# A change to a kernel

A Trainium2 kernel in raw Bass. Each change is traced through the code before it is run; then its result is given, and at the end why.

## The inputs

From the reference program:

~~~python
D_MODEL = 1024
BATCH = 1
SEQ = 1024
DEPTH = 2
GRID_W = 64
CTX_LEN = 256
N_EVEN = (DEPTH + 1) // 2
N_ODD = DEPTH // 2
EPS = 1e-6
CHUNK = 128
A_WIDTH = D_MODEL // 2
A_GROUPS = 4
A_GROUP_W = A_WIDTH // A_GROUPS
B_WIDTH = D_MODEL // 2
B_CH = 16
B_GROUPS = B_WIDTH // B_CH
B_STATE = 64
EVEN_IN = 3 * A_WIDTH + 2 * B_WIDTH
EVEN_MIX = A_WIDTH + B_WIDTH
HEAD_DIM = 128
N_Q = D_MODEL // HEAD_DIM
N_KV = 2
Q_PER_KV = N_Q // N_KV
C_WIDTH = N_Q * HEAD_DIM
KV_WIDTH = N_KV * HEAD_DIM
ODD_IN = 2 * C_WIDTH + 2 * KV_WIDTH
Q_BLOCK = 128
ROPE_THETA = 10000.0
ROPE_PAIRS = HEAD_DIM // 4
kernel_name = "hybrid_gmlp_s5_gqa_prefix_trunk"
~~~

The reference program's inputs, by name, type and shape:

~~~text
x: float32 [1, 1024, 1024]
c: float32 [1, 1024]
ctx: float32 [1, 256, 1024]
c_ctx: float32 [1024]
norm_g: float32 [2, 1024]
w_mod: float32 [2, 1024, 3072]
b_mod: float32 [2, 3072]
we_in: float32 [1, 1024, 2560]
we_out: float32 [1, 1024, 1024]
gm_v_g: float32 [1, 512]
gm_w_s: float32 [1, 4, 128, 128]
gm_b_s: float32 [1, 4, 128]
s5_lam_re: float32 [1, 2, 32, 64]
s5_lam_im: float32 [1, 2, 32, 64]
s5_log_dt: float32 [1, 2, 32]
s5_b_re: float32 [1, 2, 32, 64, 16]
s5_b_im: float32 [1, 2, 32, 64, 16]
s5_c_re: float32 [1, 2, 32, 16, 64]
s5_c_im: float32 [1, 2, 32, 16, 64]
s5_d: float32 [1, 512]
s5_w_glu: float32 [1, 512, 512]
s5_b_glu: float32 [1, 512]
wo_in: float32 [1, 1024, 2560]
wo_out: float32 [1, 1024, 1024]
q_norm_g: float32 [1, 128]
k_norm_g: float32 [1, 128]
final_g: float32 [1024]
~~~

## The kernel

This version passes the check below. Parts that the changes do not touch are left out, as marked.

~~~python
import math
from contextlib import ExitStack
import numpy as np
from concourse import mybir
F32 = mybir.dt.float32
F32R = mybir.dt.float32r
I32 = mybir.dt.int32
ACT = mybir.ActivationFunctionType
ALU = mybir.AluOpType
AX = mybir.AxisListType
P = 128
D = 1024
KT = D // P
NCTX, SEQ = 256, 1024
TOK = NCTX + SEQ
CT, LT = NCTX // P, SEQ // P
TT = CT + LT
EPS = 1e-6
# ... lines 19 to 21 left out
G = 32
HC = 16
NS = 64
# ... lines 25 to 30 left out
SLOT = 4096
NSLOT = 3
QC = 256
# ... lines 34 to 42 stand in the diff
            return es.enter_context(nc.sbuf_tensor(name, [P, n], dt))
        def sem(name):
            return es.enter_context(nc.semaphore(name))
        bop_d = nc.dram_tensor("bop_scratch", (2, P, 2, 16, P), F32, kind="Internal").ap()
        ct_d = nc.dram_tensor("cop_t_scratch", (4, P, 3, 8, P), F32, kind="Internal").ap()
        gate_d = nc.dram_tensor("gate_scratch", (LT, NKV, P, HPK, P), F32, kind="Internal").ap()
        x1_d = nc.dram_tensor("x1_scratch", (SEQ, D), F32, kind="Internal").ap()
        def region(name, n, *layouts):
            got = []
            for i, parts in enumerate(layouts):
# ... lines 53 to 65 left out
        RC, c_lo, Vh, ot_hi_c = region("region_c", 10240, [("c_lo", 0, 10240)], [("v_hi", 0, 2560), ("ot_hi_c", 6144, 3072)])
# ... lines 67 to 70 left out
        shared = sb("shared", 3072)
        ident = sb("ident", P)
        small = sb("small", 336)
        L8 = sb("lam8", P)
        rt = sb("rec_tmp", P)
        ps = es.enter_context(nc.psum_tensor("ps", [P, 8, 512], F32))
# ... lines 77 to 85 left out
        NCOL = 84
        colv = sm(NCOL)
# ... lines 88 to 96 left out
        epsc, onec = sm(1), sm(1)
# ... lines 98 to 114 left out
        Kraw = RB[:, 0:2560].rearrange("p (t f) -> p t f", f=256)
        gst = RB[:, 0:1024].rearrange("p (a n) -> p a n", a=2)
# ... lines 117 to 126 stand in the diff
        Yl = RC[:, 0:4096].rearrange("p (g s c) -> p g s c", s=CH, c=HC)
        Yc = RC[:, 4096:8192].rearrange("p (g s c) -> p g s c", s=CH, c=HC)
        hperm = RC[:, 8192:10240].rearrange("p (k t) -> p k t", t=NCTX)
        mixT = RC[:, :].rearrange("p (k t) -> p k t", t=TOK)
        qTh, qTl = (q.rearrange("p (i h q) -> p i h q", i=2, q=P) for q in (qTh, qTl))
        nm = nm.rearrange("p (i n) -> p i n", i=2)
        PF = [RC[:, a:a + 512] for a in (2560, 9216, 9728)] + [gst[:, 0], gst[:, 1]]
        Vl, Vh = (q.rearrange("p (t f) -> p t f", f=256) for q in (Vl, Vh))
        psum_p = RC[:, 3072:4096].rearrange("p (i n) -> p i n", i=2)
        GR = RC[:, 4096:4608]
        gbuf = RC[:, 5120:6144].rearrange("p (i n) -> p i n", i=2)
        OTh = [(ot_hi_a[:, D * t:D * t + D] if t < 5 else ot_hi_c[:, D * (t - 5):D * (t - 4)]).rearrange("p (h q) -> p h q", q=P)
               for t in range(LT)]
        fjunk = RC[:, 0:1024]
        zt = RA[:, 5120:7168].rearrange("p (a n) -> p a n", a=8)
        braw = RD[:, 0:1024].rearrange("p (r g h) -> p r g h", r=2, h=HC)
        cltmp = RD[:, 0:576].rearrange("p (g k o) -> p g k o", g=4, o=HC)
        BB = RD[:, 1024:2048].rearrange("p (r g h) -> p r g h", r=2, h=HC)
        Cx = RD[:, 2048:3072].rearrange("p (r g h) -> p r g h", r=2, h=HC)
# ... lines 146 to 161 left out
        shc = cutter(shared, 3072)
        lamr, lami, ldt = shc(G), shc(G), shc(G)
        s5t = [shc(G) for _ in range(24)]
        ki, kj = shc(G).bitcast(I32), shc(G).bitcast(I32)
        LP = shc(9 * 64).rearrange("p (k r g) -> p k r g", r=2, g=G)
        LPc = shc(9 * 64).rearrange("p (k r g) -> p k r g", r=2, g=G)
        LPb = shc(8 * 64).rearrange("p (k r g) -> p k r g", r=2, g=G)
        gtb = shared[:, 0:2048].rearrange("p (c f) -> p c f", c=2)
        wsT = shared[:, 2048:2560].rearrange("p (g q) -> p g q", g=4)
        bsb = shared[:, 2560:3072]
        fgb = shared[:, 1024:2048]
        qjunk = shared[:, 2304:2560]
        qss, qms, qrs = (shared[:, 2048 + 84 * i:2132 + 84 * i] for i in range(3))
        s_ld_const, s_ld_par, s_ld_b, s_ld_v, s_ld_ws, s_ld_bs = (
# ... lines 176 to 193 stand in the diff
            sem("vn_ok"), sem("vg_ok"), sem("bl_ok"), sem("bl_tr"), sem("bl_ev"), sem("cl_ok"))
        s_cop_out, s_k_mm, s_k_ev, s_t_in, s_t_out, s_par_dead = (
            sem("cop_out"), sem("k_mm"), sem("k_ev"), sem("t_in"), sem("t_out"), sem("par_dead"))
        s_hperm_ok, s_xs_mm, s_xs_eva, s_xs_evd, s_ws_tr, s_ws_ev = (
            sem("hperm_ok"), sem("xs_mm"), sem("xs_eva"), sem("xs_evd"), sem("ws_tr"), sem("ws_ev"))
        s_u_tr, s_u_ev, s_b_mm, s_b_evf, s_b_evb, s_gt_tr = (
            sem("u_tr"), sem("u_ev"), sem("b_mm"), sem("b_evf"), sem("b_evb"), sem("gt_tr"))
        s_gt_ev, s_rec, s_rec_ok, s_f_mm, s_f_ev, s_ga_ok = (
            sem("gt_ev"), sem("rec"), sem("rec_ok"), sem("f_mm"), sem("f_ev"), sem("ga_ok"))
        s_gm_mm, s_gm_ok, s_hn_f, s_hn_b, s_c_mm, s_c_ev = (
            sem("gm_mm"), sem("gm_ok"), sem("hn_f"), sem("hn_b"), sem("c_mm"), sem("c_ev"))
        s_y1_tr, s_y1_eva, s_y1_evd, s_y2_tr, s_y2_eva, s_y2_evd = (
            sem("y1_tr"), sem("y1_eva"), sem("y1_evd"), sem("y2_tr"), sem("y2_eva"), sem("y2_evd"))
        s_glu_mm, s_glu_sg, s_glu_ok, s_o_mm, s_o_t = (
            sem("glu_mm"), sem("glu_sg"), sem("glu_ok"), sem("o_mm"), sem("o_t"))
        s_o_ok, s_kv_mm, s_kv_ev, s_q_mm, s_q_ev, s_g_mm = (
            sem("o_ok"), sem("kv_mm"), sem("kv_ev"), sem("q_mm"), sem("q_ev"), sem("g_mm"))
        s_g_ev, s_k_ok, s_q_ok, s_kt_tr, s_kt_hi, s_kt_lo = (
            sem("g_ev"), sem("k_ok"), sem("q_ok"), sem("kt_tr"), sem("kt_hi"), sem("kt_lo"))
        s_hd_sq, s_hd_rt, s_ones = (
            sem("hd_sq"), sem("hd_rt"), sem("ones"))
        s_a_qT, s_a_qh, s_a_ql, s_a_mx, s_a_max, s_a_nt, s_a_nm = (
            sem("a_qT"), sem("a_qh"), sem("a_ql"), sem("a_mx"), sem("a_max"), sem("a_nt"), sem("a_nm"))
        s_a_ri, s_a_rt = sem("a_ri"), sem("a_rt")
        s_v_hi, s_v_lo, s_a_ph, s_a_pld, s_a_plp = (
            sem("v_hi"), sem("v_lo"), sem("a_ph"), sem("a_pld"), sem("a_plp"))
        s_a_s, s_a_p, s_a_sum, s_a_sm, s_a_gr, s_a_pv, s_a_o = (
            sem("a_s"), sem("a_p"), sem("a_sum"), sem("a_sm"), sem("a_gr"), sem("a_pv"), sem("a_o"))
        s_z_mm, s_z_t, s_z_ok, s_fin_sq, s_fin_rt, s_fin_g = (
            sem("z_mm"), sem("z_t"), sem("z_ok"), sem("fin_sq"), sem("fin_rt"), sem("fin_g"))
        s_bop_out = [sem(f"bop_out{i}") for i in range(2)]
        ld_x = [sem(f"ld_x{i}") for i in range(5)]
        w_in = [sem(f"w_in{i}") for i in range(NSLOT)]
        M = [("mod0", b) for b in range(6)] + [("mod1", b) for b in range(6)]
# ... lines 228 to 233 left out
        uses = [u for u, _ in early] + late
        slots = [i for _, i in early] + [2 - i % NSLOT for i in range(len(late))]
        place = {u: (slots[i], slots[:i].count(slots[i])) for i, u in enumerate(uses)}
        before = {u: ([None] + [w for w in uses[:i] if place[w][0] == place[u][0]])[-1] for i, u in enumerate(uses)}
        done_when = {M[m]: (s_mod_tr, m + 1) for m in range(12)}
        done_when |= {("v", 0): (s_v_mm, TT), ("xs", 0): (s_xs_mm, CH + 2), ("u", 0): (s_f_mm, 12), ("ga", 0): (s_f_mm, 24),
                      ("gb", 0): (s_f_mm, 36), ("glu", 0): (s_glu_mm, 12)}
        done_when |= {("bop", b): (s_b_mm, 16 * (b + 1)) for b in range(2)}
# ... lines 242 to 245 left out
        source = {"v": (we_in, W), "xs": (we_in, 3 * W), "u": (we_in, 0), "ga": (we_in, 2 * W), "gb": (we_in, 4 * W),
                  "mod0": (w_mod[0:1], 0), "mod1": (w_mod[1:2], 0), "out0": (we_out, 0), "out1": (wo_out, 0),
                  "kv": (wo_in, D), "q": (wo_in, 0), "gate": (wo_in, D + 512)}
# ... lines 249 to 253 left out
        def slot_raw(u):
            return slot(u)[:, 0:SLOT // 2].rearrange("p (k n) -> p k n", n=QC)
# ... lines 256 to 265 stand in the diff
            return (s_a_plp, n) if m % TT in on_pool else (s_a_pld, m + 1 - n)
        block = es.enter_context(nc.Block())
        @block.sync
        def _(sp):
            def ring_load(kind, b):
                u = (kind, b)
                if before[u]:
                    sp.wait_ge(*done_when[before[u]])
                dst = slot(u)
                if kind == "bop":
                    if b == 0:
                        sp.wait_ge(s_bop_out[0], 16 * 8)
                        sp.wait_ge(s_bop_out[1], 16 * 8)
                    src = bop_d[b].rearrange("p r g m -> p (r g m)")
                elif kind == "ct":
                    if b == 0:
                        sp.wait_ge(s_cop_out, 16 * 16)
                        sp.wait_ge(s_t_out, 16 * 4)
                    dst, src = dst[:, 0:3072], ct_d[b].rearrange("p r g m -> p (r g m)")
                elif kind == "glu":
                    dst = dst[:, 0:2048].rearrange("p (k n) -> p k n", n=512)
                    src = s5_w_glu[0].rearrange("(k p) n -> p k n", p=P)
                elif u in splits:
                    wt, a = source[kind]
                    dst = slot_raw(u)
                    src = wt[0][:, a + QC * b:a + QC * b + QC].rearrange("(k p) n -> p k n", p=P)
                else:
                    wt, a = source[kind]
                    dst = dst.rearrange("p (k n) -> p k n", n=512)
                    src = wt[0][:, a + 512 * b:a + 512 * b + 512].rearrange("(k p) n -> p k n", p=P)
                sp.dma_start(dst, src).then_inc(w_in[place[u][0]], 16)
            def token_loads(dst, name):
                sp.dma_start(dst[:, 0:CT, :], ctx_in[0].rearrange("(t p) f -> p t f", p=P)).then_inc(name[0], 16)
# ... lines 299 to 313 stand in the diff
            sp.wait_ge(s_h_tr, 24)
            sp.dma_start(dskip[0:HC].rearrange("p g h -> p (g h)"), s5_d.broadcast_to([HC, W])).then_inc(s_ld_ws, 16)
            sp.dma_start(wsraw, gm_w_s[0].rearrange("g p q -> p g q")).then_inc(s_ld_ws, 16)
            def cop_out(half):
                sp.wait_ge(s_cl_ok, half + 1)
                for q in range(2):
                    for r in range(2):
                        for d in range(2):
                            rows, k0 = slice(d * NS, (d + 1) * NS), 1 - d
                            sp.dma_start(ct_d[2 * half + q, rows, r].rearrange("p g (s o) -> p g s o", o=HC),
                                         CL[rows, r, 8 * q:8 * q + 8, k0:k0 + CH, :]).then_inc(s_cop_out, 16)
            def t_in(half):
                sp.wait_ge(s_k_ev, 4 * (half + 1))
                gs = slice(16 * half, 16 * half + 16)
                for s in range(CH):
                    rows = slice(HC * s, HC * s + HC)
                    sp.dma_start(Tsb[rows, gs, HC * s:P].rearrange("p g (k o) -> p g k o", o=HC),
                                 Kt[0:HC, :, 0:CH - s, :]).then_inc(s_t_in, 16)
                    if s:
                        sp.dma_start(Tsb[rows, gs, 0:HC * s].rearrange("p g (k o) -> p g k o", o=HC),
                                     Kt[32:32 + HC, :, 7 - s:7, :]).then_inc(s_t_in, 16)
            def t_out(half):
                sp.wait_ge(s_t_in, 16 * 15 * (half + 1))
                for q in range(2):
# ... lines 338 to 359 stand in the diff
            sp.dma_start(bsb, gm_b_s[0].rearrange("g (o q) -> o (g q)", o=1).broadcast_to([P, 512])).then_inc(s_ld_bs, 16)
            for u in uses[uses.index(("u", 0)):uses.index(("out0", 1)) + 1]:
                ring_load(*u)
            sp.wait_ge(s_y2_tr, 12)
            token_loads(x1, ld_x)
            ring_load("out0", 2)
# ... lines 366 to 368 left out
            sp.dma_start(L8[:], q_norm_g.broadcast_to([P, HD])).then_inc(s_ld_gain, 16)
            sp.dma_start(rt[:], k_norm_g.broadcast_to([P, HD])).then_inc(s_ld_gain, 16)
            ring_load("out0", 3)
            ring_load("kv", 0)
            ring_load("kv", 1)
# ... lines 374 to 379 left out
            for j in range(2 * NH):
                h, half = divmod(j, 2)
                sp.wait_ge(s_g_ev, j + 1)
                sp.dma_start(gate_d[4 * half:4 * half + 4, h // HPK, :, h % HPK, :].rearrange("b p q -> p b q"),
                             gst[:, half].rearrange("p (b q) -> p b q", q=P)).then_inc(s_gate_out[half], 16)
                if j % 4 == 3:
                    ring_load(*uses[uses.index(("gate", 3)) + j // 4])
            for half in range(2):
                sp.wait_ge(s_gate_out[half], 16 * NH)
            for i in range(2 * LT):
# ... lines 390 to 392 left out
                if i == 0:
                    sp.wait_ge(s_q_ok, 4 * LT)
                    sp.wait_ge(s_gt_ev, 6)
                    sp.dma_start(fgb, final_g.rearrange("(o f) -> o f", o=1).broadcast_to([P, D])).then_inc(s_ld_fin, 16)
# ... lines 397 to 406 left out
        def _(pool):
            g = nc.gpsimd
            n = [0]
            def step(ins):
                n[0] += 1
                ins.then_inc(s_pchain, 1)
                pool.wait_ge(s_pchain, n[0])
            pool.wait_ge(s_rs0, 1)
            for t in range(1, TT, 2):
                g.tensor_scalar(X[:, t], X[:, t], rstd[:, t:t + 1], None, ALU.mult).then_inc(s_xnp, 1)
            pool.wait_ge(s_par_ok, 1)
# ... lines 418 to 501 left out
        @block.scalar
        def _(act):
# ... lines 504 to 521 stand in the diff
                a.activation(junk, Xt, ACT.Square, accum_out=ssq[:, t:t + 1]).then_inc(done, 1)
            def weights_round(u):
                act.wait_ge(w_in[place[u][0]], 16 * (place[u][1] + 1))
                copy(slot_parts(u)[0], slot_raw(u)).then_inc(s_w_hi, 1)
            def mod_row(m):
                act.wait_ge(s_mod_mm, m + 1)
                copy(slot(M[m])[0:2, 0:512], ps[0:2, 6, :]).then_inc(s_mod_row, 1)
            def bop_evac(j):
# ... lines 530 to 532 left out
                copy(bstage[:, j % 2], ps[:, j % 4, :]).then_inc(s_bl_ev, 1)
            def between_tiles(work):
                for kind, i in work:
                    if kind == "rows":
                        mod_row(i)
# ... lines 538 to 544 stand in the diff
                squares(X[:, t], RB[:, 0:D], t, s_sq)
                if t == 5:
                    mod_row(0)
            act.wait_ge(s_sq, TT)
            a.activation(rstd, ssq, ACT.Sqrt, bias=epsc, scale=1.0 / D).then_inc(s_rt0, 1)
            mod_row(1)
            act.wait_ge(s_rs0, 1)
            for t in range(0, TT, 2):
                a.activation(X[:, t], X[:, t], ACT.Copy, scale=rstd[:, t:t + 1]).then_inc(s_xna, 1)
            for q, (t0, nt) in enumerate(CHUNKS):
                for k in range(KT):
                    j = KT * q + k
                    act.wait_ge(s_h_tr, j + 1)
                    copy(hT0[:, k, t0:t0 + nt], ps[:, j % 4, 0:nt]).then_inc(s_h_ev, 1)
                if q < 2:
                    mod_row(q + 2)
            act.wait_ge(s_mod_ok, 1)
            act.wait_ge(s_h_ev, 24)
            for q, (t0, nt) in enumerate(CHUNKS):
# ... lines 564 to 567 left out
            for t in range(TT):
                act.wait_ge(s_v_mm, t + 1)
                copy(vt[:, t], ps[:, 4 + t % 2, :]).then_inc(s_v_ev, 1)
                between_tiles(after_v.get(t, ()))
            act.wait_ge(s_h_evd, 12)
            act.wait_ge(s_bop_out[0], 16 * 8)
            act.wait_ge(s_bop_out[1], 16 * 8)
            copy(hperm.rearrange("p k (s n) -> p k s n", s=CH),
                 hT0[:, :, 0:NCTX].rearrange("p k (n s) -> p k s n", s=CH)).then_inc(s_hperm_ok, 1)
# ... lines 577 to 586 stand in the diff
                m = min(3, G - 3 * j)
                act.wait_ge(s_u_tr, j + 1)
                copy(U[:, 3 * j:3 * j + m, :].rearrange("p g n -> p (g n)"), ps[:, j % 4, 0:m * NCH]).then_inc(s_u_ev, 1)
# ... lines 590 to 592 left out
            for j in range(32):
                q, r = divmod(j, 2)
                act.wait_ge(s_b_mm, j + 1)
                copy(H[0:NS, 1:NCH + 1, r, 2 * q:2 * q + 2].rearrange("p n g -> p g n"),
                     ps[0:NS, j % 4, 0:2 * NCH].rearrange("p (g n) -> p g n", n=NCH)).then_inc(s_b_evf, 1)
# ... lines 598 to 601 left out
            for part in range(3):
                for fb in range(FB):
                    for q, (t0, nt) in enumerate(CHUNKS):
# ... lines 605 to 611 left out
            for r in range(2):
                mod_row(10 + r)
                copy(Hn[0:NS, r], H[0:NS, 0:NCH, r, :].rearrange("p n g -> p g n")).then_inc(s_hn_f, 1)
# ... lines 615 to 652 left out
            def x1_norms(q, tiles):
                act.wait_ge(s_rs0, q + 1)
                for t in tiles:
                    if t == 3:
                        act.wait_ge(s_x1[0], 16)
                    a.activation(xn[t], x1[:, t], ACT.Copy, scale=rstd[:, t:t + 1]).then_inc(s_xna, 1)
            for q, (t0, nt) in enumerate(CHUNKS):
# ... lines 660 to 663 left out
                cols = slice(t0 // P, (t0 + nt) // P)
                a.activation(rstd[:, cols], ssq[:, cols], ACT.Sqrt, bias=epsc, scale=1.0 / D).then_inc(s_rt1, 1)
# ... lines 666 to 676 left out
            def head_root(c0, n, seen):
                act.wait_ge(s_hd_sq, seen)
                a.activation(qrs[:, c0:c0 + n], qss[:, c0:c0 + n], ACT.Sqrt, bias=epsc, scale=1.0 / HD).then_inc(s_hd_rt, 1)
# ... lines 680 to 727 left out
            for m in range(TT * 2 * LT):
# ... lines 729 to 734 left out
                if m == 3:
                    for half in range(2):
                        act.wait_ge(s_gate_out[half], 16 * NH)
# ... lines 738 to 749 left out
            for t in range(LT):
# ... lines 751 to 753 left out
                a.activation(rstd[:, t:t + 1], ssq[:, t:t + 1], ACT.Sqrt, bias=epsc, scale=1.0 / D).then_inc(s_fin_rt, 1)
        @block.vector
        def _(dve):
            v = nc.vector
            n = [0]
            def step(ins):
                n[0] += 1
                ins.then_inc(s_chain, 1)
                dve.wait_ge(s_chain, n[0])
            def tt(o, a, b, op):
                step(v.tensor_tensor(o, a, b, op))
            def ts(o, a, s1, op1, s2=None, op2=ALU.bypass):
                step(v.tensor_scalar(o, a, s1, s2, op1, op2))
            def cp(o, a):
                step(v.tensor_copy(o, a))
            def refined(ss, m, rr):
                step(v.reciprocal(rr, rr))
                tt(ss, rr, rr, ALU.mult)
                tt(ss, ss, m, ALU.mult)
                ts(ss, ss, -0.5, ALU.mult, 1.5, ALU.add)
                tt(rr, rr, ss, ALU.mult)
            def row_rstd(c):
                ts(msq[:, c], ssq[:, c], 1.0 / D, ALU.mult, EPS, ALU.add)
# ... lines 777 to 791 stand in the diff
                ts(t4, xin, -87.0, ALU.max, 88.0, ALU.min)
                ts(ki, t4, 1.0 / math.log(2.0), ALU.mult)
                cp(kf, ki)
# ... lines 795 to 803 left out
                cp(ki, kf)
# ... lines 805 to 807 left out
            exp_(dt, ldt)
            tt(xe, lamr, dt, ALU.mult)
            exp_(mg, xe)
            tt(th, lami, dt, ALU.mult)
            ts(ki, th, 2.0 / math.pi, ALU.mult)
            cp(kf, ki)
            cp(rr, th)
# ... lines 815 to 818 left out
            ts(s_, r2, 1.0 / 362880, ALU.mult, -1.0 / 5040, ALU.add)
            for q in (1.0 / 120, -1.0 / 6, 1.0):
# ... lines 821 to 826 stand in the diff
                ts(c_, c_, q, ALU.add)
            ts(kj, ki, 1, ALU.bitwise_and)
            cp(odd, kj)
# ... lines 830 to 836 left out
            for o, add in ((sn, 0.0), (cn, 1.0)):
                ts(kf, kf, add, ALU.add)
                cp(ki, kf)
                ts(kj, ki, 1, ALU.logical_shift_right, 1, ALU.bitwise_and)
                cp(sg, kj)
                ts(sg, sg, -2.0, ALU.mult, 1.0, ALU.add)
# ... lines 843 to 851 stand in the diff
            step(v.reciprocal(den, den))
            ts(t3, lr, -1.0, ALU.add)
            tt(t1, t3, lamr, ALU.mult)
            tt(t2, li, lami, ALU.mult)
            tt(t1, t1, t2, ALU.add)
            tt(fr, t1, den, ALU.mult)
            tt(t1, li, lamr, ALU.mult)
            tt(t2, t3, lami, ALU.mult)
            tt(t1, t1, t2, ALU.subtract)
            tt(fi, t1, den, ALU.mult)
            step(v.memset(LP[:, 0, 0], 1.0))
            step(v.memset(LP[:, 0, 1], 0.0))
            cp(LP[:, 1, 0], lr)
            cp(LP[:, 1, 1], li)
            for m in (1, 2, 4):
                A = [LP[:, 1:m + 1, r] for r in range(2)]
                M = [LP[:, m, r].unsqueeze(1).broadcast_to([P, m, G]) for r in range(2)]
                O = [LP[:, m + 1:2 * m + 1, r] for r in range(2)]
                tmp = ctmp[:, 0:m * G].rearrange("p (m g) -> p m g", g=G)
                tt(O[0], A[0], M[0], ALU.mult)
                tt(tmp, A[1], M[1], ALU.mult)
                tt(O[0], O[0], tmp, ALU.subtract)
                tt(O[1], A[0], M[1], ALU.mult)
                tt(tmp, A[1], M[0], ALU.mult)
                tt(O[1], O[1], tmp, ALU.add)
            fwd, bwd = slice(0, NS), slice(NS, P)
            cp(LPc[fwd], LP[fwd])
            cp(LPc[bwd], LP[bwd, ::-1])
            cp(LPb[fwd], LP[fwd, 7::-1])
            cp(LPb[bwd], LP[bwd, 0:8])
            cp(L8[:, 0:32], LP[:, 8, 0])
# ... lines 883 to 889 stand in the diff
            tt(tmp, braw[:, 1], F[1], ALU.mult)
            tt(BB[:, 0], BB[:, 0], tmp, ALU.subtract)
# ... lines 892 to 901 stand in the diff
                v.tensor_tensor(modc[l][:, b0:b1], ps[:, 7, 64 * l + 2 * b0:64 * l + 2 * b1].rearrange("p (b c) -> p b c", c=2),
                                bmod[l][:, b0:b1].unsqueeze(2).broadcast_to([P, b1 - b0, 2]), ALU.add).then_inc(s_mod_ev, 1)
                dve.wait_ge(s_mod_ev, {4: 1, 6: 2, 10: 3, 12: 4}[k])
            def make_a(l):
                ts(hA[l], modc[l][:, 8:16], 1.0, ALU.add)
                v.tensor_tensor(hA[l], hA[l], ng[l].unsqueeze(2).broadcast_to([P, KT, 2]), ALU.mult).then_inc(s_mod_ok, 1)
                dve.wait_ge(s_mod_ok, l + 1)
            mod_evac(0, 4, 0, 16)
            make_a(0)
            dve.wait_ge(s_h_ev, 24)
            for q, (t0, nt) in enumerate(CHUNKS):
# ... lines 913 to 916 left out
            def build_cl(half):
                if half:
# ... lines 919 to 933 left out
                dve.wait_ge(s_cl_ok, half + 1)
            def k_evac(half):
                dve.wait_ge(s_ld_ws, 16 * 2)
                if half:
                    dve.wait_ge(s_t_in, 16 * 15)
                for q in range(4):
                    dve.wait_ge(s_k_mm, 4 * half + q + 1)
                    g4 = slice(4 * q, 4 * q + 4)
                    a4 = slice(16 * half + 4 * q, 16 * half + 4 * q + 4)
                    bk = ps[:, q, :].rearrange("p (g k o) -> p g k o", k=CH, o=HC)
                    cp(Kt[32:32 + HC, g4, 0:7], bk[32:32 + HC, :, 0:7])
                    cp(Kt[0:HC, g4], bk[0:HC])
                    tt(ddtmp[0:HC], ident[0:HC, 0:HC].unsqueeze(1).broadcast_to([HC, 4, HC]), dskip[0:HC, a4, :], ALU.mult)
                    v.tensor_tensor(Kt[0:HC, g4, 0], Kt[0:HC, g4, 0], ddtmp[0:HC], ALU.add).then_inc(s_k_ev, 1)
                    dve.wait_ge(s_k_ev, 4 * half + q + 1)
# ... lines 949 to 966 stand in the diff
                for q in range(4):
                    v.tensor_copy(Yc[0:CCH, :, 4 * j + q, :],
                                  ps[32 * q:32 * q + 32, 4 + j, :].rearrange("p (g c) -> p g c", c=HC)).then_inc(s_xs_evd, 1)
            mod_evac(1, 10, 0, 16)
# ... lines 971 to 1007 left out
            for r in range(2):
                v.tensor_copy(Hn[NS:P, r, :, 0:CCH], H[NS:P, CCH - 1::-1, r, :].rearrange("p n g -> p g n")).then_inc(s_hn_b, 1)
                v.tensor_copy(Hn[NS:P, r, :, CCH:NCH], H[NS:P, NCH - 1:CCH - 1:-1, r, :].rearrange("p n g -> p g n")).then_inc(s_hn_b, 1)
# ... lines 1011 to 1038 left out
            def x1_rstd(c):
                row_rstd(c)
                v.tensor_copy(small[:, 299:300], small[:, 0:1]).then_inc(s_rs0, 1)
# ... lines 1042 to 1095 left out
            def head_rstd(b, c0, n):
                cols = slice(c0, c0 + n)
# ... lines 1098 to 1108 left out
            for j in range(4 * LT):
# ... lines 1110 to 1117 left out
                if j == LT - 1:
                    for k in range(6):
# ... lines 1120 to 1122 left out
                        cols = slice(512 * q_, 512 * q_ + nt)
# ... lines 1124 to 1185 left out
            for j in range(4 * LT + 1):
# ... lines 1187 to 1192 left out
                if j > 3 * LT:
                    t = j - 3 * LT - 1
                    dve.wait_ge(s_fin_rt, t + 1)
                    row_rstd(slice(t, t + 1))
# ... lines 1197 to 1199 left out
        def _(pe):
# ... lines 1201 to 1203 left out
                pe.wait_ge(w_in[place[u][0]], 16 * (place[u][1] + 1))
                return u
# ... lines 1206 to 1222 stand in the diff
                    pe.wait_ge(s_mod_row, m)
                for k in range(KT):
                    last = te.matmul(ps[0:2, 6, :], cond[:, k], slot_kn(u)[:, k], start=k == 0, stop=k == KT - 1)
                last.then_inc(s_mod_mm, 1)
            def mod_cols(m):
                l, b = divmod(m, 6)
                pe.wait_ge(s_mod_row, m + 1)
                if m in (4, 6, 10):
                    pe.wait_ge(s_mod_ev, {4: 1, 6: 2, 10: 3}[m])
                for f in range(4):
                    o = 64 * l + 2 * (4 * b + f)
# ... lines 1234 to 1240 stand in the diff
                    j = KT * q + k
                    if j >= 4:
                        readers(j - 4)
                    for t in range(nt // P):
                        if k == 0:
                            pe.wait_ge(*x_ok(t0 // P + t))
                        last = tr(ps[:, j % 4, t * P:t * P + P], Xr[t0 // P + t][:, P * k:P * k + P])
                    last.then_inc(tr_done, 1)
            def h0_readers(j):
                pe.wait_ge(s_h_ev, j + 1)
            def x0_ok(t):
                return (s_xnp, (t + 1) // 2) if t % 2 else (s_xna, t // 2 + 1)
            def x1_ok(t):
                if t >= 3 and t % 2:
                    return s_xna, TT // 2 + (t - 1) // 2
# ... lines 1256 to 1266 left out
            pe.wait_ge(s_h_ev, 24)
            def token_major(u, bank, lhs, signal):
                for k in range(KT):
                    last = te.matmul(ps[:, bank, :], lhs(k), slot_kn(u)[:, k], start=k == 0, stop=k == KT - 1)
                last.then_inc(signal, 1)
            def lags(half):
                pe.wait_ge(s_cl_ok, half + 1)
                if half:
                    pe.wait_ge(s_k_ev, 4)
                    pe.wait_ge(s_bl_ev, 16)
                for q in range(4):
                    for m in range(4):
                        gl, g = 4 * q + m, 16 * half + 4 * q + m
                        base = P * m
                        for r in range(2):
                            te.matmul(ps[0:HC, q, base:base + HC], BB[:, r, g], Cx[:, r, g], start=r == 0, stop=r == 1)
                        for d in range(2):
                            rows, o = slice(d * NS, (d + 1) * NS), base + (HC if d == 0 else 0)
                            for r in range(2):
                                last = te.matmul(ps[32 * d:32 * d + HC, q, o:o + 7 * HC], BB[rows, r, g],
                                                 CL[rows, r, gl, 1:8].rearrange("p k o -> p (k o)"), start=r == 0, stop=r == 1)
                    last.then_inc(s_k_mm, 1)
            def bop_transposes(j):
                q, r = divmod(j, 2)
                pe.wait_ge(s_bl_ok, q // 2 + 1)
                if j >= 4:
                    pe.wait_ge(s_bl_ev, j - 3)
                else:
                    pe.wait_ge(s_k_ev, j + 1)
                for m in range(4):
                    last = tr(ps[:, j % 4, P * m:P * m + P], BL[:, r, 4 * q + m].rearrange("p s h -> p (s h)"))
                last.then_inc(s_bl_tr, 1)
            def between_tiles(work):
                for kind, i in work:
                    if kind == "rows":
                        mod_rows(i)
                    if kind == "cols":
                        mod_cols(i)
                    if kind == "lags":
                        lags(i)
# ... lines 1307 to 1313 stand in the diff
                    pe.wait_ge(s_h_eva, {0: 4, 2: 8, 6: 12}[t])
                    pe.wait_ge(s_h_evd, {0: 4, 2: 8, 6: 12}[t])
# ... lines 1316 to 1318 left out
                between_tiles(after_v.get(t, ()))
            u = arrived("xs", 0)
            pe.wait_ge(s_v_ev, TT)
            for s in range(CH):
                if s >= 2:
                    pe.wait_ge(s_xs_eva, s - 1)
                token_major(u, 4 + s % 2, lambda k: hT0[:, k, NCTX + s:TOK:CH], s_xs_mm)
                between_tiles(after_xs.get(s, ()))
            pe.wait_ge(s_hperm_ok, 1)
# ... lines 1328 to 1333 stand in the diff
                last = tr(ps[:, 5, P * g:P * g + P], wsraw[:, g])
            last.then_inc(s_ws_tr, 1)
            pe.wait_ge(s_k_ev, 8)
            for j in range(11):
                if j >= 4:
                    pe.wait_ge(s_u_ev, j - 3)
                for m in range(min(3, G - 3 * j)):
                    g = 3 * j + m
                    tr(ps[:, j % 4, NCH * m:NCH * m + CCH], Yc[0:CCH, g].rearrange("p s c -> p (s c)"))
                    last = tr(ps[:, j % 4, NCH * m + CCH:NCH * (m + 1)], Yl[:, g].rearrange("p s c -> p (s c)"))
                last.then_inc(s_u_tr, 1)
            pe.wait_ge(s_u_ev, 11)
            for j in range(32):
                q, r = divmod(j, 2)
                u = arrived("bop", q // 8)
# ... lines 1349 to 1363 left out
            pe.wait_ge(s_mod_ev, 3)
# ... lines 1365 to 1396 left out
            pe.wait_ge(s_mod_ev, 4)
# ... lines 1398 to 1409 left out
            pe.wait_ge(s_mod_ok, 2)
# ... lines 1411 to 1529 left out
            def max_rows(i):
                pe.wait_ge(s_a_max, HPK * (i + 1))
                tr(ps[0:HPK, 2, 256:256 + P], smax[:, i % 2]).then_inc(s_a_nt, 1)
# ... lines 1533 to 1572 left out
            for j in range(2 * NH):
                h, half = divmod(j, 2)
# ... lines 1575 to 1578 left out
                fs, cols = slice(P * (h % 2), P * (h % 2) + P), slice(NCTX + 512 * half, NCTX + 512 * half + 512)
# ... lines 1580 to 1623 left out
_ROPE = (np.arange(SEQ)[:, None] // 64, np.arange(SEQ)[:, None] % 64)
def kernel(**inputs):
# ... lines 1626 to 1629 left out
    def declare(name, a):
        arrays[name] = a
        args.append(nc.dram_tensor(name, a.shape, mybir.dt.from_np(a.dtype), kind="ExternalInput").ap())
# ... lines 1633 to 1640 stand in the diff
    declare("rope_cos", np.cos(ang).astype(np.float32))
    declare("rope_sin", np.sin(ang).astype(np.float32))
    out = nc.dram_tensor("out", (1, SEQ, D), F32, kind="ExternalOutput").ap()
    build(nc, *args, out)
    r = run_bass_kernel_spmd(nc, [arrays], core_ids=[0])
    return r.results[0]["out"]
~~~

## The check

Each version is built for the chip and then run in the instruction-level simulator with its race detector on. The run must end, and the outputs must be finite and agree with the reference within bounds. A version can fail by a data race, a semaphore race, a deadlock, NaN or inf, wrong values, a read of memory that it has not written, or a refusal by the build. The simulator fills memory that was never written with NaN and refuses most reads of bytes that still belong to an earlier tile.

## Change 1, to the kernel above

~~~diff
--- before.py
+++ after.py
@@ -34,9 +34,8 @@
 CHUNKS = [(0, 256), (256, 512), (768, 512)]
 LN2_HI, LN2_LO = 0.693359375, -2.12194440e-4
 PIO2 = (1.5703125, 4.83751296997e-4, 7.54978995489e-8)
-def build(nc, x, c, ctx_in, c_ctx, norm_g, w_mod, b_mod, we_in, we_out, gm_v_g, gm_w_s, gm_b_s,
-          s5_lam_re, s5_lam_im, s5_log_dt, s5_b_re, s5_b_im, s5_c_re, s5_c_im, s5_d,
-          s5_w_glu, s5_b_glu, wo_in, wo_out, q_norm_g, k_norm_g, final_g,
+def build(nc, x, ctx_in, cols_in, w_mod, we_in, we_out, gm_v_g, gm_w_s, gm_b_s,
+          lam_in, s5_log_dt, b_in, c_in, s5_d, s5_w_glu, wo_in, wo_out, q_norm_g, k_norm_g, final_g,
           ident_in, cos_in, sin_in, out):
     with ExitStack() as es:
         def sb(name, n, dt=F32):
@@ -117,10 +116,6 @@
         ones = RB[:, 1024:1152]
         Vt = RB[:, 2560:5120].rearrange("p (t f) -> p t f", f=256)
         KTh, KTl = (q.rearrange("p (j t) -> p j t", t=TOK) for q in (KTh, KTl))
-        lraw = RC[:, 0:384].rearrange("p (a m) -> p a m", a=3)
-        ldraw = RC[:, 384:386]
-        colrow = RC[:, 1536:1664]
-        craw = RC[:, 512:1536].rearrange("p (r q m) -> p r q m", r=2, m=P)
         BL = RC[:, 0:8192].rearrange("p (r g s h) -> p r g s h", r=2, g=G, h=HC)
         btmp = RC[:, 8192:9216].rearrange("p (g s h) -> p g s h", g=8, h=HC)
         bstage = RC[:, 9216:10240].rearrange("p (a m) -> p a m", a=2)
@@ -176,18 +171,18 @@
             sem("ld_const"), sem("ld_par"), sem("ld_b"), sem("ld_v"), sem("ld_ws"), sem("ld_bs"))
         s_ld_tab, s_ld_gain, s_ld_fin, s_stored, s_w_hi, s_w_lo = (
             sem("ld_tab"), sem("ld_gain"), sem("ld_fin"), sem("stored"), sem("w_hi"), sem("w_lo"))
-        s_mod_row, s_mod_tr, s_lam_ok, s_mod_ev, s_rt0, s_rs0, s_xna, s_xnp, s_h_ev = (
-            sem("mod_row"), sem("mod_tr"), sem("lam_ok"), sem("mod_ev"), sem("rt0"), sem("rs0"), sem("xna"), sem("xnp"), sem("h_ev"))
+        s_mod_row, s_mod_tr, s_mod_ev, s_rt0, s_rs0, s_xna, s_xnp, s_h_ev = (
+            sem("mod_row"), sem("mod_tr"), sem("mod_ev"), sem("rt0"), sem("rs0"), sem("xna"), sem("xnp"), sem("h_ev"))
         s_x1 = [sem(f"x1_{i}") for i in range(4)]
         s_gate_out, s_gate_in = ([sem(f"{n}{i}") for i in range(2)] for n in ("gate_out", "gate_in"))
         s_mix_hi, s_mix_lo, s_sq1, s_rt1, s_xn1, s_h1_tr = (
             sem("mix_hi"), sem("mix_lo"), sem("sq1"), sem("rt1"), sem("xn1"), sem("h1_tr"))
         s_h1_hi, s_h1_t, s_h1_lo, s_a_oh, s_a_ol = (
             sem("h1_hi"), sem("h1_t"), sem("h1_lo"), sem("a_oh"), sem("a_ol"))
-        s_chain, s_pchain, s_lraw_ok, s_par_tr, s_par_ok, s_cond_ok = (
-            sem("chain"), sem("pchain"), sem("lraw_ok"), sem("par_tr"), sem("par_ok"), sem("cond_ok"))
-        s_col_ok, s_mod_mm, s_mod_ok, s_sq, s_rt_req, s_rt_ok = (
-            sem("col_ok"), sem("mod_mm"), sem("mod_ok"), sem("sq"), sem("rt_req"), sem("rt_ok"))
+        s_chain, s_pchain, s_ld_cols, s_par_ok, s_cond_ok = (
+            sem("chain"), sem("pchain"), sem("ld_cols"), sem("par_ok"), sem("cond_ok"))
+        s_mod_mm, s_mod_ok, s_sq, s_rt_req, s_rt_ok = (
+            sem("mod_mm"), sem("mod_ok"), sem("sq"), sem("rt_req"), sem("rt_ok"))
         s_h_tr, s_h_eva, s_h_evd, s_v_mm, s_v_ev = (
             sem("h_tr"), sem("h_eva"), sem("h_evd"), sem("v_mm"), sem("v_ev"))
         s_vn_ok, s_vg_ok, s_bl_ok, s_bl_tr, s_bl_ev, s_cl_ok = (
@@ -256,10 +251,11 @@
         def slot_parts(u):
             i = place[u][0]
             return [q.rearrange("p (k n) -> p k n", n=QC) for q in (w_split[2 * i + 1], w_split[2 * i])]
-        after_v = {2: [("lags", 0)], 4: [("bop", 0)], 5: [("bop", 4)], 6: [("bop", 8)],
-                   7: [("bop", 12), ("rows", 4)], 8: [("cols", 4), ("lags", 1)]}
-        after_xs = {0: [("rows", 5)], 1: [("cols", 5), ("rows", 6)], 2: [("cols", 6)], 3: [("rows", 7)],
-                    4: [("cols", 7), ("rows", 8)], 5: [("cols", 8)], 6: [("rows", 9)], 7: [("cols", 9)]}
+        after_v = {4: [("rows", 4)], 5: [("cols", 4)], 8: [("lags", 0)]}
+        after_xs = {0: [("rows", 5)], 1: [("cols", 5), ("bop", 0)], 2: [("bop", 4)], 3: [("bop", 8)],
+                    4: [("bop", 12), ("rows", 6)], 5: [("cols", 6), ("rows", 7)], 6: [("cols", 7), ("rows", 8)],
+                    7: [("cols", 8), ("lags", 1)]}
+        after_ctx = [("rows", 9), ("cols", 9)]
         on_pool = (1, 3, 5)
         def p_rest_done(m):
             n = len(on_pool) * (m // TT) + sum(t <= m % TT for t in on_pool)
@@ -299,15 +295,11 @@
                 for t in range(0, LT, 2):
                     sp.dma_start(dst[:, CT + t:CT + t + 2, :],
                                  x[0, t * P:(t + 2) * P, :].rearrange("(t p) f -> p t f", p=P)).then_inc(name[1 + t // 2], 16)
-            sp.dma_start(ident[:], ident_in).then_inc(s_ld_const, 16)
-            r0 = 0
-            for rows in (c[0], c_ctx, b_mod[0], b_mod[1], norm_g[0], norm_g[1], s5_b_glu[0]):
-                rows = rows.rearrange("(k p) -> k p", p=P)
-                sp.dma_start(colrow[r0:r0 + rows.shape[0]], rows).then_inc(s_ld_const, 16)
-                r0 += rows.shape[0]
+            sp.dma_start(colv, cols_in).then_inc(s_ld_cols, 16)
             ring_load(*M[0])
             token_loads(X, ld_x)
-            for u in uses[1:6]:
+            sp.dma_start(ident[:], ident_in).then_inc(s_ld_const, 16)
+            for u in uses[1:7]:
                 ring_load(*u)
             sp.wait_ge(s_par_ok, 1)
             sp.dma_start(vgb, gm_v_g.broadcast_to([P, W])).then_inc(s_ld_v, 16)
@@ -338,22 +330,21 @@
                     a = 16 * half + 8 * q
                     sp.dma_start(ct_d[2 * half + q, :, 2], Tsb[:, a:a + 8, :]).then_inc(s_t_out, 16)
             cop_out(0)
+            ring_load(*M[5])
+            ring_load(*M[6])
             t_in(0)
             t_out(0)
-            ring_load(*M[4])
+            ring_load(*M[7])
             for j in range(16):
                 q, r = divmod(j, 2)
                 sp.wait_ge(s_bl_ev, j + 1)
                 sp.dma_start(bop_d[q // 4, :, r, 4 * (q % 4):4 * (q % 4) + 4, :],
                              bstage[:, j % 2].rearrange("p (g m) -> p g m", m=P)).then_inc(s_bop_out[j % 2], 16)
+            ring_load(*M[8])
             cop_out(1)
-            ring_load(*M[5])
+            ring_load(*M[9])
             t_in(1)
             t_out(1)
-            ring_load(*M[6])
-            ring_load(*M[7])
-            ring_load(*M[8])
-            ring_load(*M[9])
             ring_load("bop", 0)
             ring_load("bop", 1)
             sp.wait_ge(s_par_dead, 1)
@@ -504,18 +495,11 @@
             a = nc.scalar
             def copy(o, i):
                 return a.activation(o, i, ACT.Copy)
-            for k, tensor in enumerate((s5_lam_re, s5_lam_im)):
-                act.dma_start(lraw[0:G, k].rearrange("g (d p) -> g d p", d=2),
-                              tensor[0].rearrange("d g p -> g d p")).then_inc(s_ld_par, 16)
-            act.dma_start(ldraw[0:G], s5_log_dt[0].rearrange("d g -> g d"), allow_slow_non_contiguous=True).then_inc(s_ld_par, 16)
-            for r, tensor in enumerate((s5_c_re, s5_c_im)):
-                for d in range(2):
-                    act.dma_start(craw[:, r, :, d * NS:(d + 1) * NS],
-                                  tensor[0, d].rearrange("(q g) h p -> (g h) q p", q=4)).then_inc(s_ld_par, 16)
-            for r, tensor in enumerate((s5_b_re, s5_b_im)):
-                for d in range(2):
-                    act.dma_start(braw[d * NS:(d + 1) * NS, r],
-                                  tensor[0, d].rearrange("g p h -> p g h")).then_inc(s_ld_b, 16)
+            act.dma_start(shared[:, 0:2 * G], lam_in).then_inc(s_ld_par, 16)
+            for d in range(2):
+                act.dma_start(ldt[d * NS:(d + 1) * NS], s5_log_dt[0, d:d + 1].broadcast_to([NS, G])).then_inc(s_ld_par, 16)
+            act.dma_start(braw.rearrange("p r g h -> p (r g h)"), b_in).then_inc(s_ld_b, 16)
+            act.dma_start(Cx.rearrange("p r g h -> p (r g h)"), c_in).then_inc(s_ld_b, 16)
             def squares(Xt, junk, t, done):
                 if t:
                     act.wait_ge(done, t)
@@ -538,7 +522,7 @@
                     if kind == "bop":
                         for j in range(i, i + 4):
                             bop_evac(j)
-            act.wait_ge(s_col_ok, 1)
+            act.wait_ge(s_ld_cols, 16)
             a.activation(cond, cond, ACT.Silu).then_inc(s_cond_ok, 1)
             for t in range(TT):
                 act.wait_ge(ld_x[t // 2], 16)
@@ -577,10 +561,11 @@
             for s in range(CH):
                 act.wait_ge(s_xs_mm, s + 1)
                 copy(Yl[:, :, s, :], ps[:, 4 + s % 2, :].rearrange("p (g c) -> p g c", c=HC)).then_inc(s_xs_eva, 1)
-                if s == 5:
+                if s == 7:
                     act.wait_ge(s_rt_req, 1)
                     a.activation(rstd, msq, ACT.Sqrt).then_inc(s_rt_ok, 1)
                 between_tiles(after_xs.get(s, ()))
+            between_tiles(after_ctx)
             act.wait_ge(s_t_out, 16 * 4)
             act.wait_ge(s_ws_ev, 1)
             for j in range(11):
@@ -777,15 +762,7 @@
                 refined(ssq[:, c], msq[:, c], rstd[:, c])
             step(v.memset(epsc, EPS))
             step(v.memset(onec, 1.0))
-            dve.wait_ge(s_par_tr, 1)
-            v.tensor_copy(colv, ps[:, 6, 0:NCOL]).then_inc(s_col_ok, 1)
-            dve.wait_ge(s_ld_par, 16 * 7)
-            v.tensor_copy(lraw[0:G, 2].rearrange("g (d p) -> g d p", d=2),
-                          ldraw[0:G].unsqueeze(2).broadcast_to([G, 2, NS])).then_inc(s_lraw_ok, 1)
-            dve.wait_ge(s_par_tr, 2)
-            for k, dst in enumerate((lamr, lami, ldt)):
-                v.tensor_copy(dst, ps[:, 7, 32 * k:32 * k + 32]).then_inc(s_lam_ok, 1)
-            dve.wait_ge(s_lam_ok, 3)
+            dve.wait_ge(s_ld_par, 16 * 3)
             (dt, xe, kf, rr, ex, mg, s_, c_, r2, odd, sg, sn, cn, lr, li, fr, fi, t1, t2, t3, den, msk, t4, th) = s5t
             def exp_(o, xin):
                 ts(msk, xin, -87.0, ALU.is_ge)
@@ -821,6 +798,9 @@
                 tt(s_, s_, r2, ALU.mult)
                 ts(s_, s_, q, ALU.add)
             tt(s_, s_, rr, ALU.mult)
+            dve.wait_ge(s_rt0, 1)
+            row_rstd(slice(0, TT))
+            v.tensor_copy(small[:, 335:336], small[:, 334:335]).then_inc(s_rs0, 1)
             ts(c_, r2, -1.0 / 3628800, ALU.mult, 1.0 / 40320, ALU.add)
             for q in (-1.0 / 720, 1.0 / 24, -0.5, 1.0):
                 tt(c_, c_, r2, ALU.mult)
@@ -843,9 +823,6 @@
                 tt(o, o, sg, ALU.mult)
             tt(lr, mg, cn, ALU.mult)
             tt(li, mg, sn, ALU.mult)
-            dve.wait_ge(s_rt0, 1)
-            row_rstd(slice(0, TT))
-            v.tensor_copy(small[:, 335:336], small[:, 0:1]).then_inc(s_rs0, 1)
             tt(den, lamr, lamr, ALU.mult)
             tt(t1, lami, lami, ALU.mult)
             tt(den, den, t1, ALU.add)
@@ -883,7 +860,7 @@
             cp(L8[:, 32:64], LP[:, 8, 0])
             cp(L8[:, 64:96], LP[:, 8, 1])
             ts(L8[:, 96:128], LP[:, 8, 1], -1.0, ALU.mult)
-            dve.wait_ge(s_ld_b, 16 * 4)
+            dve.wait_ge(s_ld_b, 16 * 2)
             F = [q.unsqueeze(2).broadcast_to([P, G, HC]) for q in (fr, fi)]
             tmp = ctmp.rearrange("p (g h) -> p g h", h=HC)
             tt(BB[:, 0], braw[:, 0], F[0], ALU.mult)
@@ -892,10 +869,7 @@
             tt(BB[:, 1], braw[:, 1], F[0], ALU.mult)
             tt(tmp, braw[:, 0], F[1], ALU.mult)
             tt(BB[:, 1], BB[:, 1], tmp, ALU.add)
-            dve.wait_ge(s_par_tr, 4)
-            cp(Cx[:, 0], ps[:, 4, :].rearrange("p (g h) -> p g h", h=HC))
-            v.tensor_scalar(Cx[:, 1], ps[:, 5, :].rearrange("p (g h) -> p g h", h=HC), -1.0, None,
-                            ALU.mult).then_inc(s_par_ok, 1)
+            v.tensor_scalar(Cx[:, 1], Cx[:, 1], -1.0, None, ALU.mult).then_inc(s_par_ok, 1)
             dve.wait_ge(s_par_ok, 1)
             def mod_evac(l, k, b0, b1):
                 dve.wait_ge(s_mod_tr, k)
@@ -949,18 +923,18 @@
             build_cl(0)
             k_evac(0)
             build_cl(1)
-            k_evac(1)
+            mod_evac(0, 6, 16, 24)
             for t in range(TT):
                 dve.wait_ge(s_v_ev, t + 1)
                 step(v.bn_stats(bnst, vt[:, t]))
                 step(v.bn_aggr(mv[:, t], bnst))
-            mod_evac(0, 6, 16, 24)
             ts(msq.unsqueeze(2), mv[:, :, 1:2], EPS, ALU.add)
             v.tensor_copy(ssq, msq).then_inc(s_rt_req, 1)
             dve.wait_ge(s_rt_ok, 1)
             refined(ssq, msq, rstd)
             for t in range(TT):
                 v.tensor_scalar(vt[:, t], vt[:, t], mv[:, t, 0:1], rstd[:, t:t + 1], ALU.subtract, ALU.mult).then_inc(s_vn_ok, 1)
+            k_evac(1)
             dve.wait_ge(s_bl_tr, 16)
             for j in range(2):
                 dve.wait_ge(s_xs_mm, CH + j + 1)
@@ -1206,17 +1180,7 @@
             def tr(o, i):
                 m = i.shape[0]
                 return te.transpose(o, i, ident[0:m, 0:m])
-            pe.wait_ge(s_ld_const, 16 * 8)
-            tr(ps[:, 6, 0:NCOL], colrow[0:NCOL]).then_inc(s_par_tr, 1)
-            pe.wait_ge(s_ld_par, 16 * 7)
-            pe.wait_ge(s_lraw_ok, 1)
-            for k in range(3):
-                last = tr(ps[:, 7, 32 * k:32 * k + 32], lraw[0:G, k])
-            last.then_inc(s_par_tr, 1)
-            for r in range(2):
-                for q in range(4):
-                    last = tr(ps[:, 4 + r, P * q:P * q + P], craw[:, r, q])
-                last.then_inc(s_par_tr, 1)
+            pe.wait_ge(s_ld_const, 16)
             def mod_rows(m):
                 u = arrived(*M[m])
                 if m:
@@ -1234,7 +1198,6 @@
                     last = tr(ps[:, 7, o:o + 2], slot(M[m])[0:2, P * f:P * f + P])
                 last.then_inc(s_mod_tr, 1)
             pe.wait_ge(s_cond_ok, 1)
-            pe.wait_ge(s_lam_ok, 3)
             def to_features(q, Xr, x_ok, tr_done, readers):
                 t0, nt = CHUNKS[q]
                 for k in range(KT):
@@ -1307,7 +1270,6 @@
                     if kind == "bop":
                         for j in range(i, i + 4):
                             bop_transposes(j)
-            pe.wait_ge(s_par_ok, 1)
             u = arrived("v", 0)
             for t in range(TT):
                 if t in (0, 2, 6):
@@ -1328,6 +1290,7 @@
             for j in range(2):
                 pe.wait_ge(s_xs_eva, 7 + j)
                 token_major(u, 4 + j, lambda k: hperm[:, k, P * j:P * j + P], s_xs_mm)
+            between_tiles(after_ctx)
             pe.wait_ge(s_xs_evd, 8)
             pe.wait_ge(s_ld_ws, 32)
             for g in range(4):
@@ -1633,8 +1596,15 @@
     names = ["x", "c", "ctx", "c_ctx", "norm_g", "w_mod", "b_mod", "we_in", "we_out", "gm_v_g", "gm_w_s", "gm_b_s",
              "s5_lam_re", "s5_lam_im", "s5_log_dt", "s5_b_re", "s5_b_im", "s5_c_re", "s5_c_im", "s5_d",
              "s5_w_glu", "s5_b_glu", "wo_in", "wo_out", "q_norm_g", "k_norm_g", "final_g"]
-    for name in names:
-        declare(f"in_{name}", np.ascontiguousarray(inputs[name]))
+    laid = {name: inputs[name] for name in names}
+    rows = [inputs[name].reshape(-1, P) for name in ("c", "c_ctx", "b_mod", "norm_g", "s5_b_glu")]
+    laid["cols"] = np.concatenate(rows).T
+    laid["lam"] = np.stack([inputs[name][0].transpose(0, 2, 1).reshape(P, G) for name in ("s5_lam_re", "s5_lam_im")], 1).reshape(P, 2 * G)
+    laid["s5_b"] = np.stack([inputs[name][0].transpose(0, 2, 1, 3).reshape(P, G * HC) for name in ("s5_b_re", "s5_b_im")], 1).reshape(P, -1)
+    laid["s5_c"] = np.stack([inputs[name][0].transpose(0, 3, 1, 2).reshape(P, G * HC) for name in ("s5_c_re", "s5_c_im")], 1).reshape(P, -1)
+    for name in ("x", "ctx", "cols", "w_mod", "we_in", "we_out", "gm_v_g", "gm_w_s", "gm_b_s", "lam", "s5_log_dt", "s5_b", "s5_c",
+                 "s5_d", "s5_w_glu", "wo_in", "wo_out", "q_norm_g", "k_norm_g", "final_g"):
+        declare(f"in_{name}", np.ascontiguousarray(laid[name]))
     freqs = 10000.0 ** (-np.arange(HD // 4, dtype=np.float32) / np.float32(HD // 4))
     ang = np.concatenate([(p.astype(np.float32) * freqs).astype(np.float32) for p in _ROPE], axis=1)
     declare("identity", np.eye(P, dtype=np.float32))
~~~

### Trace

1. Hunks in order.
- `build` signature: host-laid `cols_in`, `lam_in`, `b_in`, `c_in` replace raw tensors.
- Aliases `lraw`, `ldraw`, `colrow`, `craw` in RC go.
- Semaphores `lam_ok`, `lraw_ok`, `par_tr`, `col_ok` go; `s_ld_cols` comes.
- `after_v`, `after_xs`, `after_ctx`: bop work moves from v tiles 4 to 7 to xs steps 1 to 4; `lags(0)` goes to v 8, `lags(1)` to xs 7, mod 9 after the context tiles.
- SP: one DMA fills `colv`; `ident` loads later; `uses[1:7]`; M5 to M9 loads are reordered around `t_in`, `t_out`, `cop_out` and the bop stores.
- ACT: DMAs into `shared[:, 0:64]`, `ldt`, `braw`, `Cx`; Silu waits `s_ld_cols`; the `s_rt_req` wait moves from s 5 to s 7; `after_ctx` is added.
- DVE: parameter transposes' evacuations go; `row_rstd` moves up; its marker copy reads column 334; `s_ld_b` count becomes 32; `Cx[:, 1]` is negated in place; `k_evac(1)` and `mod_evac(0, 6, ...)` move.
- PE: parameter transposes (banks 4 to 7) and the `s_lam_ok`, `s_par_ok` waits go; `after_ctx` is added.
- Host: layouts are computed in numpy.

2. Host layouts. Columns: 8 + 8 + 48 + 16 + 4 = 84 = `NCOL`, in the old order. `lam`: (2, G, NS) transposed to (2, NS, G) and reshaped to (128, 32), stacked to 64 columns; `lamr`, `lami` are the first two cuts of `shared`, so columns 0:64 fit. `s5_b` gives (d n, r, g, h), as the old `braw` DMA did. `s5_c` by `(0, 3, 1, 2)` gives (d n, g, h), equal to the old transposed `craw`. `ldt` gets each direction's row on 64 partitions. The values are right.

3. DMA counts. `s_ld_par` receives 1 + 2 = 3 DMAs, and DVE waits 48. `s_ld_b` receives 2, and DVE waits 32 before `braw` and `Cx` are read. `s_ld_const` receives 1, and PE waits 16. Each waits for the full total, which the Trainium skill's DMA page gives as the only value that proves all data landed.

4. `bmod` and `ng` on DVE: is their DMA ordered? `mod_evac` waits `s_mod_tr`; PE's work follows `s_cond_ok`, which ACT raises after `act.wait_ge(s_ld_cols, 16)`. That chain covers them.

5. What else did `s_col_ok` carry? DVE runs `step(v.memset(epsc, EPS))` and formerly raised `s_col_ok` afterwards, with ACT waiting for it. ACT now waits `s_ld_cols` (SP), `ld_x` (SP), `s_sq` (itself) and, in `mod_row(0)`, `s_mod_mm` (PE). PE waits `s_ld_const`, `s_cond_ok` and `w_in`; its former DVE waits here, `s_lraw_ok` and `s_lam_ok`, are gone. Then `a.activation(rstd, ssq, ACT.Sqrt, bias=epsc, ...)` reads `epsc`. No printed wait orders DVE's memset before it. In time the memset comes first by a wide margin, but this is a missing edge that a strict detector can name.

6. Column 334: the cuts of `small` are left out, so nothing is concluded.

7. Ring loads. The `early` list is left out. M4 was the load after `uses[1:6]`, so `uses[6]` being M4 is consistent. With v and two alternating mod slots, M7 would need `s_mod_tr` 6, given by `cols 5` at xs 1, before bop 0. That could work, though the slots are not printed.

8. bop across PE, ACT and SP. PE raises `s_bl_tr` in `bop_transposes(j)`; ACT copies into `bstage[:, j % 2]` and raises `s_bl_ev`; SP waits `s_bl_ev, j + 1` and stores, raising `s_bop_out[j % 2]`. All 16 stores give 8 · 16 = 128 on each semaphore. Who issues ACT's `bop_evac(0)` now? Only `between_tiles(after_xs.get(s, ()))` at s = 1.

9. ACT's order between the v loop and the xs loop is printed and untouched:
`act.wait_ge(s_bop_out[0], 16 * 8)`
`act.wait_ge(s_bop_out[1], 16 * 8)`
`copy(hperm...)`.
Only then comes `for s in range(CH)`. In the old code, bop 0 to 15 ran in v tiles 4 to 7, ahead of the waits. In the new `after_v`, tile 4 has rows 4, tile 5 cols 4 (nothing for ACT) and tile 8 lags 0 (nothing for ACT). After tile 9, ACT has issued no `bop_evac`, so `s_bl_ev` = 0.

10. Can anything else raise these? `s_bl_ev` is printed only in ACT's `bop_evac`; `s_bop_out` only in SP's loop, whose j = 0 trip needs `s_bl_ev` ≥ 1. So `s_bop_out` stays 0, ACT stays at the wait for 128, and its `bop_evac(0)` sits behind it in the same stream. The cycle is closed.

11. How the others stop. PE issues xs 0 and `rows 5`, giving `s_mod_mm` 6. At xs 1, `cols 5` waits `s_mod_row` 6, which ACT's `mod_row(5)` in xs 0 would raise; PE stops there. SP's bop loop is not fed either. DVE's `mod_evac(0, 6, ...)` waits `s_mod_tr` 6 for ever. Nothing earlier releases ACT.

12. Moved DVE work. `row_rstd` between the sine and cosine polynomials uses `msq`, `ssq`, `rstd`, disjoint by name from `s5t`. `k_evac(1)` after the normalisation waits `s_t_in` 240 and `s_k_mm` 5 to 8, which lie past the stall. ACT's `s_rt_req` wait at s = 7 is likewise not reached.

13. Ranking. The ACT wait for 128 on both `s_bop_out` semaphores before the first `bop_evac` stops every schedule. The unordered `epsc` read happens earlier in the run and could be reported first if the detector flags it on the spot; the bytes themselves would be right. The certain stall is taken as the forecast, with the `epsc` race as the main alternative.

Verdict before the run: it deadlocks (chance of passing: 2 in 100).

### Result

The version failed with a data race.

~~~text
RaceCondition: Single-core race (core 0)
READ(small) without proper synchronization with prior op WRITE(small) which is DVE instruction #1, but this READ is only synchronized with DVE instructions through #0.
Prior Instruction I-3445 : DVE Memset out=[dt.float32@small_set+254:[[336, 128], [1, 1]]] mode=Const constant=897988541  update:S[chain]++1
Current Instruction I-1324 : ACT Activation wait:S[sq]>=10 out=[dt.float32@small_set+232:[[336, 128], [1, 10]]] in=[dt.float32@small_set+212:[[336, 128], [1, 10]], dt.float32@small_set+254:[[336, 128], [1, 1]], 0.0009765625, 0] func=ActivationFunctionType.Sqrt  update:S[rt0]++1
~~~

## Trying a fix

Step 5 found this: the memset is DVE instruction #1 writing `epsc` at `small` column 254, and the `ACT.Sqrt` waiting `S[sq]>=10` reads it. ACT needs `s_chain` at 2, covering `onec`. Steps 9 and 10 also hold, and `Yl` overlaps `BL`, so bop must precede xs.

~~~diff
--- before.py
+++ after.py
@@ -252,7 +252,8 @@
             i = place[u][0]
             return [q.rearrange("p (k n) -> p k n", n=QC) for q in (w_split[2 * i + 1], w_split[2 * i])]
-        after_v = {4: [("rows", 4)], 5: [("cols", 4)], 8: [("lags", 0)]}
-        after_xs = {0: [("rows", 5)], 1: [("cols", 5), ("bop", 0)], 2: [("bop", 4)], 3: [("bop", 8)],
-                    4: [("bop", 12), ("rows", 6)], 5: [("cols", 6), ("rows", 7)], 6: [("cols", 7), ("rows", 8)],
+        after_v = {4: [("rows", 4)], 5: [("cols", 4)], 8: [("lags", 0)],
+                   9: [("bop", 0), ("bop", 4), ("bop", 8), ("bop", 12)]}
+        after_xs = {0: [("rows", 5)], 1: [("cols", 5)],
+                    4: [("rows", 6)], 5: [("cols", 6), ("rows", 7)], 6: [("cols", 7), ("rows", 8)],
                     7: [("cols", 8), ("lags", 1)]}
         after_ctx = [("rows", 9), ("cols", 9)]
@@ -332,8 +333,6 @@
             cop_out(0)
             ring_load(*M[5])
-            ring_load(*M[6])
             t_in(0)
             t_out(0)
-            ring_load(*M[7])
             for j in range(16):
                 q, r = divmod(j, 2)
@@ -341,4 +340,6 @@
                 sp.dma_start(bop_d[q // 4, :, r, 4 * (q % 4):4 * (q % 4) + 4, :],
                              bstage[:, j % 2].rearrange("p (g m) -> p g m", m=P)).then_inc(s_bop_out[j % 2], 16)
+            ring_load(*M[6])
+            ring_load(*M[7])
             ring_load(*M[8])
             cop_out(1)
@@ -524,4 +525,5 @@
                             bop_evac(j)
             act.wait_ge(s_ld_cols, 16)
+            act.wait_ge(s_chain, 2)
             a.activation(cond, cond, ACT.Silu).then_inc(s_cond_ok, 1)
             for t in range(TT):
@@ -801,5 +803,5 @@
             dve.wait_ge(s_rt0, 1)
             row_rstd(slice(0, TT))
-            v.tensor_copy(small[:, 335:336], small[:, 334:335]).then_inc(s_rs0, 1)
+            v.tensor_copy(small[:, 335:336], epsc).then_inc(s_rs0, 1)
             ts(c_, r2, -1.0 / 3628800, ALU.mult, 1.0 / 40320, ALU.add)
             for q in (-1.0 / 720, 1.0 / 24, -0.5, 1.0):
~~~

Each chained increment follows the last, so `s_chain` at 2 orders both constants before ACT. After v tile 9, bop finishes before the `s_bop_out` waits, `hperm` and `Yl`. Loads of M6 and M7 follow the bop stores, so a wait for `cols 5` cannot block them; M8 and M9 still arrive in time. The marker copy reads `epsc`, certainly written. Left-out slots, region overlaps and waits in `build_cl` remain the main risk. Chance of passing: 66 in 100.

The patched version passed the check.

The pass confirms that the five hunks together suffice in the simulator; the patched version was not run on a chip. The patch cures the race. For the reported read of `epsc`, `s_chain` at 1 would do; the count of 2 adds `onec`, whose readers are not printed. The wait could stand just before the Sqrt, since the Silu needs neither constant. It gives up bop between the xs steps and the early loads of M6 and M7. Moving those loads guesses at left-out slots, and the new marker source at left-out cuts; no run tested either of these edits alone.

## Why change 1 failed

A read on another engine needs a wait chain from the write, however much earlier the write is likely to run; the message reports a read without one. Before the change DVE waited for both memsets through `step`, then raised `s_col_ok`, and ACT waited for it before its first activation. PE's `s_lam_ok` wait was a second edge from DVE, and it went too.

The stall has its own rule: a wait must not stand, in one engine's stream, ahead of the only work that can lead to its count. The patched version keeps that order, with all sixteen bop evacuations before the `s_bop_out` waits.

The Trainium skill's architecture overview calls unsynchronised concurrent access a real hazard. Here the memset waits for nothing and the Sqrt follows the loads of ten tiles (five DMAs) and their ten Square passes, so wrong bytes on a chip are unlikely but not excluded (not run).

The trace in hindsight. Step 5 found the exact fault: "No printed wait orders DVE's memset before it." Step 13 went wrong by ranking it below the stall, as something that "could be reported first if the detector flags it on the spot". The check judges wait chains, and this edge is missing on every schedule, so the race was just as certain. The Sqrt also stands well before `act.wait_ge(s_bop_out[0], 16 * 8)` in ACT's own stream, so the run meets it first. Both facts were in the printed code.

The stall of steps 8 to 11 holds on recount, but the failing run stopped before that point, so no run showed it. The trace also missed a further fault: `BL` is `RC[:, 0:8192]` and `Yl` is `RC[:, 0:4096]`, so ACT's copy into `Yl` at xs 0 would overwrite part of `BL` before the bop transposes placed at xs 1 to 4 read it. Moving the `s_bop_out` waits alone would therefore not have been enough. No run showed this fault either.

To carry over. When a change replaces an engine's completion signal with a DMA's semaphore, list every earlier write of that engine that the old wait also covered, constants included. If two faults are each certain in one engine's stream, forecast the one whose instruction comes first there, and count a missing wait chain between two engines' conflicting accesses as certain under a race detector whatever the timing.
